# A change to a kernel

A Trainium2 kernel in raw Bass. Each change is traced through the code before it is run; then its result is given, and at the end why.

## The inputs

From the reference program:

~~~python
D_MODEL = 1024
BATCH = 1
SEQ = 512
DEPTH = 2
DEC_BATCH = 8
DEC_SEQ = 8
PAST_LEN = 1024
PAGE_SIZE = 128
N_A_LAYERS = (DEPTH + 1) // 2
N_C_LAYERS = DEPTH // 2
MIX_WIDTH = D_MODEL
S5_WIDTH = MIX_WIDTH // 2
S5_GROUP = 16
S5_GROUPS = S5_WIDTH // S5_GROUP
S5_STATE = 64
S5_DT_MIN = 0.001
S5_DT_MAX = 0.1
MOBA_HEADS = 8
MOBA_HEAD_DIM = (MIX_WIDTH - S5_WIDTH) // MOBA_HEADS
MOBA_BLOCK = 256
MOBA_TOPK = 3
MOBA_QCHUNK = 16
ROPE_THETA = 500000.0
ROPE_DIM = MOBA_HEAD_DIM // 4
HGRN_WIDTH = MIX_WIDTH // 2
HGRN_HEADS = 4
HGRN_HEAD_DIM = HGRN_WIDTH // HGRN_HEADS
HGRN_CHUNK = 64
SB_HEADS = 8
SB_HEAD_DIM = (MIX_WIDTH - HGRN_WIDTH) // SB_HEADS
SB_QBLOCK = 128
IN_A = S5_WIDTH + 3 * MOBA_HEADS * MOBA_HEAD_DIM
IN_C = 4 * HGRN_WIDTH + 3 * SB_HEADS * SB_HEAD_DIM
D_FF = 2816
CONV_W = 3
PLE_DIM = 256
POOL_NUM = 5
POOL_DEN = 4
EPS = 1e-6
NEG = -1e30
kernel_name = 'hybrid_s5_moba_hgrn2_stickbreak_step'
~~~

The reference program's inputs, by name, type and shape:

~~~text
x_prompt: float32 [1, 512, 1024]
x_sample: float32 [8, 8, 1024]
p_prompt: float32 [2, 1, 512, 256]
p_sample: float32 [2, 8, 8, 256]
cache_moba_k: float32 [1, 80, 128, 8, 64]
cache_moba_v: float32 [1, 80, 128, 8, 64]
state_s5_re: float32 [1, 8, 32, 64]
state_s5_im: float32 [1, 8, 32, 64]
state_hgrn: float32 [1, 8, 4, 128, 128]
cache_sb_k: float32 [1, 80, 128, 8, 64]
cache_sb_v: float32 [1, 80, 128, 8, 64]
state_ffn: float32 [2, 8, 2, 5632]
page_table: int32 [8, 8]
g_mix_pre: float32 [2, 1024]
g_mix_post: float32 [2, 1024]
g_ffn_pre: float32 [2, 1024]
g_ffn_post: float32 [2, 1024]
w_ffn_up: float32 [2, 1024, 5632]
w_ffn_conv: float32 [2, 3, 5632]
b_ffn_conv: float32 [2, 5632]
w_ffn_down: float32 [2, 2816, 1024]
w_ple_proj: float32 [2, 256, 1024]
w_ple_gate: float32 [2, 1024, 1024]
g_ple: float32 [2, 1024]
w_in_a: float32 [1, 1024, 2048]
w_out_a: float32 [1, 1024, 1024]
s5_a_re: float32 [1, 32, 64]
s5_a_im: float32 [1, 32, 64]
s5_log_dt: float32 [1, 32]
s5_b_re: float32 [1, 32, 64, 16]
s5_b_im: float32 [1, 32, 64, 16]
s5_c_re: float32 [1, 32, 16, 64]
s5_c_im: float32 [1, 32, 16, 64]
s5_d: float32 [1, 32, 16]
s5_w_glu: float32 [1, 512, 512]
s5_b_glu: float32 [1, 512]
w_in_c: float32 [1, 1024, 3584]
w_out_c: float32 [1, 1024, 1024]
hgrn_lb: float32 [2, 512]
g_hgrn_norm: float32 [1, 128]
~~~

## The kernel

This version passes the check below. Parts that the changes do not touch are left out, as marked.

~~~python
from contextlib import ExitStack
import concourse.bass as bass
import numpy as np
from concourse import mybir
F32 = mybir.dt.float32
F32R = mybir.dt.float32r
I32 = mybir.dt.int32
ALU = mybir.AluOpType
ACT = mybir.ActivationFunctionType
AXX = mybir.AxisListType.X
P = 128
D = 1024
KD = D // P
TP = 512
NB = 8
TS = 8
NS = NB * TS
T = TP + NS
HALF = T // 2
DEPTH = 2
# ... lines 21 to 36 left out
HH = 4
CL = 128
NCL = TP // CL
LEVELS = [64, 32, 16, 8, 4, 2, 1]
EPS = 1e-6
NEG = -1e30
ATT_SCALE = HD ** -0.5
# ... lines 44 to 49 left out
VEC = {}
# ... lines 51 to 54 left out
    VEC[_name] = _at
    _at += _n
NVEC = _at
CON = {"ident": 0, "ones": P, "rot": 2 * P, "tri": 3 * P}
NCON = 4 * P + NB
LCON = [{"cos": 0, "sin": T, "causal": 2 * T, "new": 2 * T + P},
        {"reset": 0, "level": T, "causal": T + 7 * 64, "new": T + 7 * 64 + P}]
NLCON = 2 * T + P + NB // 2 * NS
def build(nc, A):
    with ExitStack() as ctx:
        def sb(name, cols, dt=F32, parts=P):
            return ctx.enter_context(nc.sbuf_tensor("sb_" + name, [parts, cols], dt))
        def sem(name):
            return ctx.enter_context(nc.semaphore(name))
# ... lines 69 to 80 left out
        y_sb = sb2("y_sb", KD * T)
        con = sb("con", NCON)
        lcon = sb("lcon", NLCON)
        vec = sb("vec", DEPTH * NVEC)
# ... lines 85 to 88 left out
        psum = ctx.enter_context(nc.psum_tensor("psum", [P, 8, 512], F32))
# ... lines 90 to 104 left out
        ident, ones, rot, tri = (con[:, CON[x]:CON[x] + P] for x in ("ident", "ones", "rot", "tri"))
        eps_col = small[:, 0:1]
# ... lines 107 to 113 left out
        def vcol(layer, name, k=0):
            c = layer * NVEC + VEC[name] + k
            return vec[:, c:c + 1]
        pe_stage, act_stage, dve_stage = sem("pe_stage"), sem("act_stage"), sem("dve_stage")
# ... lines 118 to 125 left out
        dve_step, act_step = sem("dve_step"), sem("act_step")
        sq_ready, rs_ready = sem("sq_ready"), sem("rs_ready")
        part_sq, part_sum, prod_ready, late_norm = sem("part_sq"), sem("part_sum"), sem("prod_ready"), sem("late_norm")
        stored = sem("stored")
# ... lines 130 to 132 left out
            def do(self, ins):
                self.n += 1
                ins.then_inc(self.s, 1)
                self.eng.wait_ge(self.s, self.base + self.n)
# ... lines 137 to 264 left out
        def act_split_rhs(e, src, high, after=None):
# ... lines 266 to 287 left out
        def mm_split(e, out, w, x, kb, first=True, last=True, x_parts=None):
            for k in range(kb):
                if x_parts is not None:
                    e.eng.wait_ge(xl_ready, x_parts + k + 1)
                for half in range(2):
                    cols = slice(half * HALF, (half + 1) * HALF)
# ... lines 294 to 336 left out
        def act_rstd(e, t, cols, ready=None):
# ... lines 338 to 384 left out
        def dve_update(e, layer, gain, half, arrive=None, rs=True):
# ... lines 386 to 406 left out
        def act_split_half(e, src, high, half, after=None):
# ... lines 408 to 417 left out
        def mm_half(e, out, w, x, half, x_parts=None, ks=range(KD)):
# ... lines 419 to 626 left out
        def act_rope(e, acc):
            for m in range(9):
                if m < 8:
                    t = acc.next("act")
                    wait_filled(e, t)
                    e.eng.activation(halves(zqk[:, m, :]), pair(t.s), ACT.Copy).then_inc(copied["act"], 1)
# ... lines 633 to 659 left out
        kp_full, mt_zero = sem("kp_full"), sem("mt_zero")
        tables_ready, hin_ready, roped = sem("tables_ready"), sem("hin_ready"), sem("roped")
        mt_in = [sem("mt_in0"), sem("mt_in1")]
# ... lines 663 to 698 left out
        def act_s5_states(e, acc):
            for ri in range(2):
                for j in range(2):
                    t = acc.next("act")
                    wait_filled(e, t)
                    e.eng.activation(xw[ri][:, 8 * j:8 * j + 8, :].rearrange("p (b g) n -> p b (g n)", b=2),
                                     psum[:, 2 * t.s:2 * t.s + 2, :], ACT.Copy).then_inc(copied["act"], 1)
            for ri in range(2):
                for j in range(2):
                    t = acc.next("act")
                    wait_filled(e, t)
                    e.eng.activation(halves(hin[ri][:, 8 * j:8 * j + 8, :].rearrange("p g c -> p (g c)")), pair(t.s),
                                     ACT.Copy).then_inc(copied["act"], 1)
            for j in range(4):
# ... lines 713 to 717 left out
                e.eng.activation(kp[j % 2].rearrange("p (i g) n -> p g i n", g=2),
                                 psum[0:SC, 2 * t.s:2 * t.s + 2, :].rearrange("p g (i n) -> p g i n", i=4),
                                 ACT.Copy).then_inc(copied["act"], 1)
# ... lines 721 to 777 left out
        def sp_s5_kernels(ld):
            ld.sp.wait_ge(mt_zero, 1)
            for j in range(4):
                ld.sp.wait_ge(kp_full, j + 1)
# ... lines 782 to 824 left out
        def act_s5_out(e, acc):
            for what, j, t in s5_out_tiles(acc):
# ... lines 827 to 832 left out
                else:
                    e.eng.activation(y[:, j, :].rearrange("p (c b s) -> p b s c", b=2, s=4),
                                     pair(t.s).rearrange("p b (s c) -> p b s c", s=4),
                                     ACT.Copy).then_inc(copied["act"], 1)
# ... lines 837 to 843 left out
        def act_glu(e, acc):
            for m in range(4):
                t = acc.next("act")
                wait_filled(e, t)
                e.eng.activation(halves(sgate[:, m, :]), pair(t.s), ACT.Sigmoid, bias=vcol(0, "b_glu", m))\
# ... lines 849 to 880 left out
        def between(pieces, u, last, due):
            apart, units = due
            for x in range(u, 8 * NPAIR + 16) if u == last else [u]:
                for i, p in enumerate(pieces):
                    for d in units:
                        if apart * i + d == x:
                            next(p, None)
        kv_in = [sem(f"kv_in{i}") for i in range(4)]
        queries, k_used, v_used, z_copied, bias_ready, sw_ready, wt_full, wt_ready, rden_ready, o_scaled, ot_full, y_copied = (
# ... lines 890 to 903 stand in the diff
                            src = cache[bass.ds(ids[s][g], 1)]
                            src = src.rearrange("a p n -> p (a n)") if len(cache.shape) == 3 else \
                                src.rearrange("a p c n -> p (a c n)")
                            eng.dma_start(kv[at + s][:, g, :], src).then_inc(kv_in[at + s], 16)
            pair_of(0, NB * layer - 1 if layer else None)
            with eng.Fori(1, NPAIR) as i:
                pair_of(i, NB * layer - 1 + 2 * i)
        def pe_sample_pair(e, layer, i):
            pe = e.eng
            n = NPAIR * layer + i
            if i == 0:
                pe.wait_ge(queries, layer + 1)
            for s in range(2):
                pe.wait_ge(kv_in[s], 16 * NPG * (n + 1))
                keys = kv[s].rearrange("p g (c n) -> p g c n", c=4)
                for half in range(2):
                    for c in range(4):
                        last = pe.matmul(psum[32 * c:32 * c + 32, 5 + half, :], qz[:, c, i, s, :],
                                         keys[:, 4 * half:4 * half + 4, c, :], start=(s == 0), stop=(s == 1))
# ... lines 923 to 932 left out
            for g in range(NPG):
                pe.transpose(psum[:, 5 + g // 4, (g % 4) * P:(g % 4 + 1) * P], wz[:, g * P:(g + 1) * P], ident)
            pe.transpose(s_newt, wz[:, PAST:KEYS], ident).then_inc(wt_full, 1)
# ... lines 936 to 953 left out
        def act_turned(e, n):
# ... lines 955 to 959 left out
            act.activation(wt[0:NS, NPG, :], s_newt, ACT.Copy).then_inc(wt_ready, 1)
# ... lines 961 to 990 left out
        sco_ready, nmx_ready, prob_ready, pn_ready, ptr_ready, pt_ready, o_unit, o_copied = (
            sem(x) for x in ("sco_ready", "nmx_ready", "prob_ready", "pn_ready", "ptr_ready", "pt_ready", "o_unit", "o_copied"))
# ... lines 993 to 1026 left out
        def act_moba_prompt(e):
            act = e.eng
            def copy_out(c):
                act.wait_ge(o_unit, 8 * (c + 1))
                act.activation(y[:, 4 + c, 0:TP], psum[:, 4, :], ACT.Copy).then_inc(o_copied, 1)
            act.wait_ge(stored, 16 * 5)
            act.preload_act_table_set("natural_log_exp_and_others")
            samples = [act_moba_sample(e, i) for i in range(NPAIR)]
            for u in range(len(UNITS) + 1):
                if u < len(UNITS):
# ... lines 1037 to 1041 left out
                    act.activation(pb[u % 2][:, 0:n], psum[:, u % 2, 0:n], ACT.Exp, scale=ATT_SCALE,
                                   bias=stat[:, 2 + u % 2:3 + u % 2], accum_out=stat[:, 4 + u % 2:5 + u % 2])\
                       .then_inc(prob_ready, 1)
                if u >= 1:
# ... lines 1046 to 1049 left out
                    act.activation(ptb[(u - 1) % 2][:, 0:i + 1, :], psum[:, 2 + (u - 1) % 2, 0:P * (i + 1)]
                                   .rearrange("p (j n) -> p j n", j=i + 1), ACT.Copy).then_inc(pt_ready, 1)
# ... lines 1052 to 1056 left out
        def dve_moba_prompt(e):
            v, do = e.eng, e.st.do
            v.wait_ge(stored, 16 * 5)
# ... lines 1060 to 1093 left out
        def dve_moba_sample(e, i):
            v, do, w, m = e.eng, e.st.do, wz, sst
            tt = v.tensor_tensor
            sums, eq, late, pen, mx, nmx, bias, den = (m[:, 0:4], m[:, 4:8], m[:, 8:12], m[:, 12:16], m[:, 30:36],
# ... lines 1098 to 1101 left out
            new = lcon[:, LCON[0]["new"] + NS * i:LCON[0]["new"] + NS * (i + 1)]
            do(v.scalar_tensor_tensor(w[:, PAST:KEYS], s_new, ATT_SCALE, new, ALU.mult, ALU.add))
            blocks = psum[:, 5:7, :].rearrange("p b n -> p (b n)").rearrange("p (j x) -> p j x", j=4)
# ... lines 1105 to 1117 left out
            v.tensor_scalar(bias, pen, nmx, None, ALU.add).then_inc(bias_ready, 1)
# ... lines 1119 to 1134 left out
        fst_in, pt_in, pw_in = sem("fst_in"), sem("pt_in"), sem("pw_in")
        conv_a, conv_d, geg_ready, x_new = sem("conv_a"), sem("conv_d"), sem("geg_ready"), sem("x_new")
# ... lines 1137 to 1152 left out
        def sp_dense(ld, slot0, slabs_n, at, per=1):
# ... lines 1154 to 1309 left out
        def sp_up(ld, n0):
            sp = ld.sp
# ... lines 1312 to 1586 left out
        def sp_layer_end(ld, at, up_stage, pre):
# ... lines 1588 to 1594 left out
            for s in (pe_stage, act_stage, dve_stage):
                ld.sp.wait_ge(s, up_stage)
            plew_row = ld.row + KD
            for j in range(2):
                ld.sp.dma_start(plew[:, j], A["w8"][plew_row + j].rearrange("p (k n) -> p k n", k=KD)).then_inc(pw_in, 16)
# ... lines 1600 to 1612 left out
        def heads(at, n=T):
            return cut(at, HH * n).rearrange("p (h t) -> p h t", h=HH)
        qh, kh, bh, gh = (heads(take(HH * T)) for _ in range(4))
        vh = cut(take(4 * 512), 4 * 512).rearrange("p (i n) -> p i n", i=4)
        vhs = cut(take(512), 512)
        s0_at = take(NB * HH * P)
        s0 = cut(s0_at, NB * HH * P).rearrange("p (b h v) -> p b h v", b=NB, h=HH)
        sp_state = cut(take(HH * P), HH * P).rearrange("p (h v) -> p h v", h=HH)
        att_at = take(HH * NCL * P)
        att = cut(att_at, HH * NCL * P).rearrange("p (u t) -> p u t", t=CL)
        att_s = cut(take(HH * NS), HH * NS).rearrange("p (h t) -> p h t", h=HH)
        assert _c[0] <= 26300, _c[0]
        ex = a_sb[:, 0:HH * T].rearrange("p (h t) -> p h t", h=HH)
        qe = a_sb[:, HH * T:HH * T + HH * HALF].rearrange("p (h t) -> p h t", h=HH)
        kt = a_sb[:, HH * T:HH * T + 2048].rearrange("p (u d) -> p u d", d=P)
        kt_s = rstd[0:NS, 0:HH * P].rearrange("p (h d) -> p h d", h=HH)
        ke = y_sb[:, 0:HH * T].rearrange("p (h t) -> p h t", h=HH)
        lv_tmp = y_sb[:, HH * T:HH * T + 1024]
        lv_tmp_s = y_sb[0:NS, HH * T + 1024:HH * T + 1024 + HH * 32]
        vx = y_sb[0:NS, 0:HH * NB * P].rearrange("p (h b v) -> p h b v", h=HH, b=NB)
# ... lines 1633 to 1643 left out
        def pe_proj_c(e, acc):
            t = rows_tiles(acc)
            e.eng.wait_ge(x_new, 2 * KD * e.pre + KD)
            for g in range(2):
# ... lines 1648 to 1652 left out
                else:
                    wait_emptied(e, t["p"])
                    pe_squares(e, psum[:, 2 * t["p"].s, 0:HALF], 1, range(KD)).then_inc(acc_ready, 1)
# ... lines 1656 to 1690 left out
        def dve_proj_c(e, acc):
# ... lines 1692 to 1697 left out
            a0, a1 = (vec[:, NVEC + VEC[x]:NVEC + VEC[x] + 4] for x in ("lb0", "lb1"))
            do(tt(m, a0, a1, ALU.max))
            do(tt(e0, a0, m, ALU.subtract))
            do(tt(e1, a1, m, ALU.subtract))
# ... lines 1702 to 1708 left out
            do(tt(lb, lb, e0, ALU.subtract))
# ... lines 1710 to 1720 left out
            for m in range(20):
# ... lines 1722 to 1728 left out
                do(v.tensor_scalar(bh[:, i, :], kh[:, i, :], oml[:, i:i + 1], lb[:, i:i + 1], ALU.mult, ALU.add))
                do(v.tensor_scalar(kh[:, i, :], bh[:, i, :], -1.0, 1.0, ALU.mult, ALU.add))
        def sp_proj_c(ld, n):
            for j in range(4):
                ld.load(j, n + 9)
            for j in range(4):
                ld.load(4 + j, n + 12)
            sp_split_first(ld)
            sp_dense_split(ld, 20, n + 32)
        lf_ready, b_ready, dg_ready, ex_ready, exa_ready, qk_ready, lv_ready, kk_ready, kt_ready, ktc_ready = (
            sem(x) for x in ("lf_ready", "b_ready", "dg_ready", "ex_ready", "exa_ready", "qk_ready", "lv_ready", "kk_ready",
# ... lines 1740 to 1746 stand in the diff
                hh, c = divmod(u, NCL)
                pe.matmul(psum[:, u // 4, (u % 4) * P:(u % 4 + 1) * P], kh[:, hh, c * CL:(c + 1) * CL],
                          qh[:, hh, c * CL:(c + 1) * CL], start=True, stop=True)
            for hh in range(HH):
                last = pe.matmul(psum[0:NS, 4, hh * NS:(hh + 1) * NS], kh[:, hh, TP:T], qh[:, hh, TP:T],
# ... lines 1752 to 1934 stand in the diff
        DUE_C = {"pe": (8, (4, 7, 11, 12, 13, 14)), "act": (8, (8, 9, 10, 11)), "dve": (8, (8, 10, 13, 14))}
        zs_ready, zc_ready, nz_ready, l_ready, sp_ready, tt_ready, d_ready, w_ready, ow_ready, ocp_ready = (
            sem(x) for x in ("zs_ready", "zc_ready", "nz_ready", "l_ready", "sp_ready", "tt_ready", "d_ready", "w_ready",
                             "ow_ready", "ocp_ready"))
        SBU = [(hh, j) for hh in range(NH) for j in (3, 2, 1, 0)]
        def pe_sb_prompt(e):
            pe = e.eng
            samples = [pe_sample_pair(e, 1, i) for i in range(NPAIR)]
            for u in range(len(SBU) + 2):
# ... lines 1944 to 1950 left out
                if 1 <= u <= len(SBU):
# ... lines 1952 to 1958 left out
                    if j < 3:
                        pe.matmul(psum[:, 2 + b, P:n], tri, s_t[b][:, P:n], start=True, stop=False)
                        last = pe.matmul(psum[:, 2 + b, P:n], ones, r_t[b][:, P:n], start=False, stop=True)
                    last.then_inc(tt_ready, 1)
                if u >= 2:
# ... lines 1964 to 1968 left out
                    pe.matmul(psum[r0:r0 + 64, 4, j * P:TP], vt[:, j, hh * HD:(hh + 1) * HD], w_t[u % 2][:, 0:n],
                              start=(j == 3), stop=True, skip_group_check=True).then_inc(ow_ready, 1)
                between(samples, u, len(SBU) + 1, DUE_C["pe"])
        def act_sb_prompt(e):
            act = e.eng
            act.preload_act_table_set("natural_log_exp_and_others")
            def copy_out(c):
                act.wait_ge(ow_ready, 8 * (c + 1))
                act.activation(y[:, 4 + c, 0:TP], psum[:, 4, :], ACT.Copy).then_inc(ocp_ready, 1)
            samples = [act_sb_sample(e, i) for i in range(NPAIR)]
            for u in range(len(SBU) + 2):
                if 1 <= u <= len(SBU):
# ... lines 1981 to 1983 left out
                    act.activation(e_t[b][:, 0:n], e_t[b][:, 0:n], ACT.Ln, bias=one_col).then_inc(l_ready, 1)
                if u >= 2:
# ... lines 1986 to 1989 left out
                    act.activation(w_t[b][:, 0:n], w_t[b][:, 0:n], ACT.Exp).then_inc(w_ready, 1)
                if u < len(SBU):
# ... lines 1992 to 1995 left out
                    act.activation(z_t[b][:, 0:n], psum[:, b, 0:n], ACT.Copy, scale=ATT_SCALE).then_inc(zc_ready, 1)
# ... lines 1997 to 1999 left out
        def dve_sb_prompt(e):
# ... lines 2001 to 2005 left out
            for u in range(len(SBU) + 2):
                if u >= 2:
# ... lines 2008 to 2011 left out
                    tt(w_t[b][:, 0:n], z_t[b][:, 0:n], psum[:, 2 + b, 0:n], ALU.subtract).then_inc(d_ready, 1)
# ... lines 2013 to 2035 left out
        def act_sb_sample(e, i):
            act, z, x = e.eng, wz, we
            act.wait_ge(k_used, NB + 2 * i + 2)
            act.activation(z[:, 0:PAST].rearrange("p (a n) -> p a n", a=2), psum[:, 5:7, :], ACT.Copy,
                           scale=ATT_SCALE).then_inc(z_copied, 1)
# ... lines 2041 to 2043 left out
            act.activation(x, x, ACT.Ln, bias=one_col).then_inc(soft_ready, 1)
            yield
            act.wait_ge(sub_ready, i + 1)
            act.activation(z, z, ACT.Exp).then_inc(sw_ready, 1)
# ... lines 2048 to 2050 left out
        def dve_sb_sample(e, i):
# ... lines 2052 to 2055 left out
            new = lcon[:, LCON[1]["new"] + NS * i:LCON[1]["new"] + NS * (i + 1)]
            do(stt(z[:, PAST:KEYS], s_new, ATT_SCALE, new, ALU.mult, ALU.add))
# ... lines 2058 to 2062 left out
            do(v.tensor_tensor_scan(out=x[:, ::-1], data0=one_col.to_broadcast([P, KEYS]), data1=x[:, ::-1], initial=0.0,
                                    op0=ALU.mult, op1=ALU.add))
            tt(z, z, x, ALU.subtract).then_inc(sub_ready, 1)
            yield
            yield from dve_outputs(e, i, NPAIR + i, None)
        y_stored = sem("y_stored")
        @block.sync
        def _(sp):
            sp.dma_start(con[:, :], A["con"]).then_inc(con_in, 16)
            sp.dma_start(small[:, :], A["small"]).then_inc(con_in, 16)
            for k in range(KD):
                sp.dma_start(h[:, k], A["x"].rearrange("(k p) t -> p k t", p=P)[:, k]).then_inc(x_in[k], 16)
            sp.dma_start(vec[:, :], A["vec"]).then_inc(vec_in, 16)
            sp.dma_start(pages[0:1, :], A["pages"]).then_inc(pages_in, 16)
            sp.dma_start(lcon[:, :], A["lcon"][0]).then_inc(lcon_in, 16)
            for dst, name in S5_LOADS:
                sp.dma_start(dst, A[name]).then_inc(s5_in, 16)
            ld = Loader(sp)
            sp_proj_a(ld, 1)
            at = 1 + 29 + 12 + 8
            ld.load(0, at + 2)
            ld.load(1, at + 4)
            at += 4
            def after_keys():
                sp_split_first(ld)
                for s in (pe_stage, act_stage, dve_stage):
# ... lines 2089 to 2095 stand in the diff
            for s in (pe_stage, act_stage, dve_stage):
                sp.wait_ge(s, 3)
            sp.dma_start(lcon[:, :], A["lcon"][1]).then_inc(lcon_in, 16)
# ... lines 2099 to 2108 stand in the diff
                    sp.wait_ge(h_new, (10 + half) * KD + k + 1)
                    sp.dma_start(A["o_h"].rearrange("(k p) t -> p k t", p=P)[:, k, COLS[half]], h[:, k, COLS[half]])\
                        .then_inc(y_stored, 16)
            sp.wait_ge(y_stored, 16 * 2 * KD)
        @block.gpsimd
        def _(eng):
            def ended(stage):
                for s in (pe_stage, act_stage, dve_stage):
                    eng.wait_ge(s, stage)
            def store(dst, src):
                eng.dma_start(dst, src).then_inc(stored, 16)
# ... lines 2120 to 2127 left out
            ended(3)
            eng.dma_start(fst, A["ffn_st"][0]).then_inc(fst_in, 16)
            ended(4)
            store(A["o_ffn"][0], fo)
            ended(4)
            eng.dma_start(ptile, A["p"][0].rearrange("(k p) t -> p k t", p=P)).then_inc(pt_in, 16)
            ended(5)
            eng.wait_ge(stored, 16 * 6)
            eng.dma_start(s0, A["hgrn_st"]).then_inc(hg_in, 16)
# ... lines 2137 to 2144 stand in the diff
            eng.dma_start(fst, A["ffn_st"][1]).then_inc(fst_in, 16)
            ended(8)
            store(A["o_ffn"][1], fo)
            ended(8)
            eng.dma_start(ptile, A["p"][1].rearrange("(k p) t -> p k t", p=P)).then_inc(pt_in, 16)
            eng.wait_ge(stored, eng_stores[0])
        @block.scalar
        def _(eng):
            e, acc = Engine(eng, act_stage, act_step), Acc()
# ... lines 2154 to 2166 left out
            eng.wait_ge(stored, 16 * 6)
# ... lines 2168 to 2171 left out
            eng.wait_ge(stored, 16 * 11)
# ... lines 2173 to 2177 left out
        def _(eng):
            e, acc = Engine(eng, dve_stage, dve_step), Acc()
# ... lines 2180 to 2200 left out
            eng.wait_ge(stored, 16 * 6)
# ... lines 2202 to 2206 left out
            eng.wait_ge(stored, 16 * 11)
# ... lines 2208 to 2239 left out
def shape_constants():
    con = np.zeros((P, NCON), np.float32)
# ... lines 2242 to 2250 left out
    lcon = np.zeros((2, P, NLCON), np.float32)
# ... lines 2252 to 2260 left out
    kb, kt = np.divmod(np.arange(NS), TS)
    qs, qt = r // 16 % 2, r % TS
    same = kb[None, None, :] == 2 * np.arange(NB // 2)[None, :, None] + qs[:, None, None]
    def new(ok):
# ... lines 2265 to 2283 left out
def lay_out(x):
    A = {}
# ... lines 2286 to 2288 left out
    vec = np.zeros((P, DEPTH * NVEC), np.float32)
# ... lines 2290 to 2340 left out
def kernel(**inputs):
# ... lines 2342 to 2345 left out
    A = {n: nc.dram_tensor(n, v.shape, mybir.dt.from_np(v.dtype), kind="ExternalInput").ap() for n, v in arrays.items()}
    for n, shape in OUTS.items():
        A[n] = nc.dram_tensor(n, shape, F32, kind="ExternalOutput").ap()
    build(nc, A)
    r = run_bass_kernel_spmd(nc, [arrays], core_ids=[0]).results[0]
    def keys(v, n):
# ... lines 2352 to 2368 left out
~~~

## The check

Each version is built for the chip and then run in the instruction-level simulator with its race detector on. The run must end, and the outputs must be finite and agree with the reference within bounds. A version can fail by a data race, a semaphore race, a deadlock, NaN or inf, wrong values, a read of memory that it has not written, or a refusal by the build. The simulator fills memory that was never written with NaN and refuses most reads of bytes that still belong to an earlier tile. The race detector takes semaphore waits and drains, with what follows from them, as order. Queue order serves between TensorE's matmuls and transposes, except in the row-tile case below; on another engine it does not order a compute instruction's write after an earlier compute instruction's read, whatever the distance. It also counts as data races, when nothing orders them, two engines on one PSUM bank and 32-partition quadrant, reads included; two matmuls from different row tiles of one tiling mode into one bank and quadrant; and two Pool instructions in which different Q7 cores both read or both write the same 16 partitions, the cores being counted from each operand's start partition. A wait on an engine's compute instruction covers its earlier compute instructions. Most reads of SBUF or PSUM bytes last written under another tensor's name are refused, padding included.

## Change 1, to the kernel above

~~~diff
--- before.py
+++ after.py
@@ -890,14 +890,14 @@
             sem(x) for x in ("queries", "k_used", "v_used", "z_copied", "bias_ready", "sw_ready", "wt_full", "wt_ready",
                              "rden_ready", "o_scaled", "ot_full", "y_copied"))
         neg_ready, soft_ready, sub_ready = sem("neg_ready"), sem("soft_ready"), sem("sub_ready")
-        def sp_stream(eng, keys, values, layer, after_keys=None):
+        def sp_stream(eng, keys, values, layer, gate_at, gate):
             def pair_of(i, n):
                 ids = [[eng.value_load(pages[0:1, bass.ds((2 * i + s) * NPG + g, 1)], min_val=0,
                                        max_val=keys.shape[0] - 1) for g in range(NPG)] for s in range(2)]
                 for cache, at, used in ((keys, 0, k_used), (values, 2, v_used)):
-                    if at == 2 and n is None:
-                        after_keys()
                     for s in range(2):
+                        if at + s == gate_at and isinstance(i, int):
+                            gate()
                         if n is not None:
                             eng.wait_ge(used, n + s)
                         for g in range(NPG):
@@ -1740,7 +1740,12 @@
                              "kt_ready", "ktc_ready"))
         st_mm, st_new, vx_ready, sk_mm, sk_new, os_ready, oc_ready, osq_ready, ors_ready = (
             sem(x) for x in ("st_mm", "st_new", "vx_ready", "sk_mm", "sk_new", "os_ready", "oc_ready", "osq_ready", "ors_ready"))
-        hg_in = sem("hg_in")
+        hg_in, exb_ready, qx_ready = sem("hg_in"), sem("exb_ready"), sem("qx_ready")
+        GROUPS = (slice(0, 2), slice(2, 4))
+        def level_bank(i, g):
+            return (5 if i % 2 == 0 else 0) + g
+        def sample_bank(i):
+            return 7 if i % 2 == 0 else 2
         def pe_hgrn(e):
             pe = e.eng
             for u in range(16):
@@ -1752,183 +1757,213 @@
                                  start=True, stop=True)
             last.then_inc(dg_ready, 1)
             for i, w in enumerate(LEVELS):
-                pe.wait_ge(qk_ready, i + 1)
-                b0 = 5 if i % 2 == 0 else 0
-                for u in range(16):
+                for g in range(2):
+                    pe.wait_ge(qk_ready, 2 * i + g + 1)
+                    for u in range(8):
+                        hh, c = 2 * g + u // NCL, u % NCL
+                        last = pe.matmul(psum[:, level_bank(i, g), u * 64:(u + 1) * 64], ke[:, hh, c * CL:(c + 1) * CL],
+                                         qe[:, hh, c * 64:(c + 1) * 64], start=True, stop=True)
+                    if w <= TS // 2:
+                        for hh in (2 * g, 2 * g + 1):
+                            last = pe.matmul(psum[0:NS, sample_bank(i), hh * 32:(hh + 1) * 32], ke[:, hh, TP:T],
+                                             qe[:, hh, 256:288], start=True, stop=True)
+                    last.then_inc(lv_ready, 1)
+            for g in range(2):
+                pe.wait_ge(kk_ready, g + 1)
+                for u in range(8 * g, 8 * g + 8):
                     hh, c = divmod(u, NCL)
-                    last = pe.matmul(psum[:, b0 + u // 8, (u % 8) * 64:(u % 8 + 1) * 64], ke[:, hh, c * CL:(c + 1) * CL],
-                                     qe[:, hh, c * 64:(c + 1) * 64], start=True, stop=True)
-                if w <= TS // 2:
-                    for hh in range(HH):
-                        last = pe.matmul(psum[0:NS, b0 + 2, hh * 32:(hh + 1) * 32], ke[:, hh, TP:T],
-                                         qe[:, hh, 256:288], start=True, stop=True)
-                last.then_inc(lv_ready, 1)
-            pe.wait_ge(kk_ready, 1)
-            for u in range(16):
-                hh, c = divmod(u, NCL)
-                pe.transpose(psum[:, u // 4, (u % 4) * P:(u % 4 + 1) * P], ke[:, hh, c * CL:(c + 1) * CL], ident)
-            for hh in range(HH):
-                last = pe.transpose(psum[0:NS, 4, hh * P:(hh + 1) * P], ke[:, hh, TP:T], ident)
-            last.then_inc(kt_ready, 1)
-            pe.wait_ge(ktc_ready, 1)
-            for c in range(NCL):
+                    pe.transpose(psum[:, u // 4, (u % 4) * P:(u % 4 + 1) * P], ke[:, hh, c * CL:(c + 1) * CL], ident)
+                for hh in (2 * g, 2 * g + 1):
+                    last = pe.transpose(psum[0:NS, 4, hh * P:(hh + 1) * P], ke[:, hh, TP:T], ident)
+                last.then_inc(kt_ready, 1)
+            def states(c):
                 for hh in range(HH):
                     last = pe.matmul(psum[:, 5 + c % 2, hh * P:(hh + 1) * P], kt[:, NCL * hh + c, :],
                                      vh[:, c, hh * P:(hh + 1) * P], start=True, stop=True)
                 last.then_inc(st_mm, 1)
+            def out_of(hh, c):
+                return psum[:, hh, c * CL:(c + 1) * CL]
+            pe.wait_ge(ktc_ready, 2)
+            states(0)
+            for hh in range(HH):
+                for c in range(NCL):
+                    pe.matmul(out_of(hh, c), vh[:, c, hh * P:(hh + 1) * P], att[:, NCL * hh + c, :], start=(c == 0),
+                              stop=(c == 0), skip_group_check=True)
+            pe.wait_ge(ktc_ready, 3)
+            for hh in range(HH):
+                pe.matmul(psum[:, 4, hh * NS:(hh + 1) * NS], vhs[0:NS, hh * P:(hh + 1) * P], att_s[0:NS, hh, :],
+                          start=(hh == 0), stop=False, skip_group_check=True)
+            pe.wait_ge(hg_in, 16)
+            pe.wait_ge(qx_ready, 1)
+            for c in range(NCL):
+                if c + 1 < NCL:
+                    if c == 1:
+                        pe.wait_ge(st_new, 1)
+                    states(c + 1)
                 if c:
                     pe.wait_ge(st_new, c)
-                for hh in range(HH):
-                    o = psum[:, hh, c * CL:(c + 1) * CL]
-                    last = pe.matmul(o, vh[:, c, hh * P:(hh + 1) * P], att[:, NCL * hh + c, :], start=True, stop=(c == 0))
-                    if c:
-                        last = pe.matmul(o, sp_state[:, hh, :], qh[:, hh, c * CL:(c + 1) * CL], start=False, stop=True)
-                last.then_inc(os_ready, 1)
-            pe.wait_ge(hg_in, 16)
-            for hh in range(HH):
+                    for hh in range(HH):
+                        last = pe.matmul(out_of(hh, c), sp_state[:, hh, :], qh[:, hh, c * CL:(c + 1) * CL], start=False,
+                                         stop=True, skip_group_check=True)
+                    last.then_inc(os_ready, 1)
                 for b in range(NB):
-                    o = psum[:, 4, hh * NS + b * TS:hh * NS + (b + 1) * TS]
-                    pe.matmul(o, vhs[0:NS, hh * P:(hh + 1) * P], att_s[0:NS, hh, b * TS:(b + 1) * TS],
-                              start=True, stop=False)
-                    last = pe.matmul(o, s0[:, b, hh, :], qh[:, hh, TP + b * TS:TP + (b + 1) * TS],
-                                     start=False, stop=True)
+                    last = pe.matmul(psum[:, 4, c * NS + b * TS:c * NS + (b + 1) * TS], s0[:, b, c, :],
+                                     qh[:, c, TP + b * TS:TP + (b + 1) * TS], start=False, stop=True, skip_group_check=True)
             last.then_inc(os_ready, 1)
+            def sample_state(hh):
+                for g in range(2):
+                    last = pe.matmul(psum[:, (5, 6, 7, 4)[2 * (hh % 2) + g], :], kt_s[:, hh, :], vx[:, hh, 4 * g:4 * g + 4, :],
+                                     start=True, stop=True)
+                last.then_inc(sk_mm, 1)
+            def norm_sums(g):
+                pe.wait_ge(osq_ready, g + 1)
+                for i, hh in enumerate((2 * g, 2 * g + 1)):
+                    for half in range(2):
+                        last = pe.matmul(psum[:, 2 * i + half, 0:HALF], ones, bh[:, hh, half * HALF:(half + 1) * HALF],
+                                         start=True, stop=True)
+                last.then_inc(ors_ready, 1)
             pe.wait_ge(vx_ready, 1)
             pe.wait_ge(st_new, NCL)
-            for hh in range(HH):
-                b0 = 5 if hh % 2 == 0 else 0
-                if hh == 1:
-                    pe.wait_ge(oc_ready, 1)
-                if hh >= 2:
-                    pe.wait_ge(sk_new, hh - 1)
-                for g in range(2):
-                    last = pe.matmul(psum[:, b0 + g, :], kt_s[:, hh, :],
-                                     vx[:, hh, 4 * g:4 * g + 4, :], start=True, stop=True)
-                last.then_inc(sk_mm, 1)
-            pe.wait_ge(osq_ready, 1)
-            pe.wait_ge(sk_new, HH)
-            for hh in range(HH):
-                for half in range(2):
-                    last = pe.matmul(psum[:, 2 * hh + half, 0:HALF], ones, bh[:, hh, half * HALF:(half + 1) * HALF],
-                                     start=True, stop=True)
-            last.then_inc(ors_ready, 1)
+            sample_state(0)
+            pe.wait_ge(oc_ready, 2)
+            sample_state(1)
+            norm_sums(0)
+            pe.wait_ge(sk_new, 1)
+            sample_state(2)
+            pe.wait_ge(sk_new, 2)
+            sample_state(3)
+            pe.wait_ge(exa_ready, 2 * len(LEVELS) + 3)
+            norm_sums(1)
         def act_hgrn(e):
             act = e.eng
             act.preload_act_table_set("natural_log_exp_and_others")
-            act.activation(bh, bh, ACT.Ln).then_inc(lf_ready, 1)
+            for g in GROUPS:
+                act.activation(bh[:, g, :], bh[:, g, :], ACT.Ln).then_inc(lf_ready, 1)
             for i, w in enumerate(LEVELS):
-                act.wait_ge(ex_ready, i + 1)
-                x = ex if w <= TS // 2 else ex[:, :, 0:TP]
-                act.activation(x, x, ACT.Exp).then_inc(exa_ready, 1)
-            act.wait_ge(qk_ready, len(LEVELS))
-            act.activation(ex, bh, ACT.Exp)
-            act.wait_ge(ex_ready, len(LEVELS) + 1)
-            act.activation(ke, ke, ACT.Exp).then_inc(exa_ready, 1)
-            act.wait_ge(kt_ready, 1)
-            act.activation(kt.rearrange("p (b u) d -> p b (u d)", b=4), psum[:, 0:4, :], ACT.Copy)
+                for n, g in enumerate(GROUPS):
+                    act.wait_ge(ex_ready, 2 * i + n + 1)
+                    x = ex[:, g, :] if w <= TS // 2 else ex[:, g, 0:TP]
+                    act.activation(x, x, ACT.Exp).then_inc(exa_ready, 1)
+            for n, g in enumerate(GROUPS):
+                act.wait_ge(ex_ready, 2 * len(LEVELS) + n + 1)
+                act.activation(ke[:, g, :], ke[:, g, :], ACT.Exp).then_inc(exa_ready, 1)
+            act.activation(ex, bh, ACT.Exp).then_inc(exb_ready, 1)
+            for n in range(2):
+                act.wait_ge(kt_ready, n + 1)
+                act.activation(kt[:, 8 * n:8 * n + 8, :].rearrange("p (b u) d -> p b (u d)", b=2), psum[:, 2 * n:2 * n + 2, :],
+                               ACT.Copy).then_inc(ktc_ready, 1)
             act.activation(kt_s, psum[0:NS, 4, :].rearrange("p (h d) -> p h d", h=HH), ACT.Copy).then_inc(ktc_ready, 1)
-            act.wait_ge(os_ready, NCL + 1)
-            act.activation(kh[:, :, 0:TP], psum[:, 0:4, :], ACT.Copy)
-            act.activation(kh[:, :, TP:T], psum[:, 4, 0:HH * NS].rearrange("p (h t) -> p h t", h=HH), ACT.Copy)\
-               .then_inc(oc_ready, 1)
-            act.wait_ge(oc_ready, 1)
-            act.activation(bh, kh, ACT.Square).then_inc(osq_ready, 1)
-            act.wait_ge(ors_ready, 1)
-            e.st.do(act.activation(ex.rearrange("p h (a n) -> p (h a) n", a=2), psum[:, :, 0:HALF], ACT.Ln,
-                                   scale=1.0 / P, bias=eps_col))
-            act.activation(ex, ex, ACT.Exp, scale=-0.5).then_inc(exa_ready, 1)
+            act.wait_ge(os_ready, NCL)
+            for g in GROUPS:
+                act.activation(kh[:, g, 0:TP], psum[:, g, :], ACT.Copy)
+                act.activation(kh[:, g, TP:T], psum[:, 4, g.start * NS:g.stop * NS].rearrange("p (h t) -> p h t", h=2),
+                               ACT.Copy).then_inc(oc_ready, 1)
+            for n, g in enumerate(GROUPS):
+                act.wait_ge(oc_ready, n + 1)
+                act.activation(bh[:, g, :], kh[:, g, :], ACT.Square).then_inc(osq_ready, 1)
+            for n, g in enumerate(GROUPS):
+                act.wait_ge(ors_ready, n + 1)
+                act.wait_ge(sk_new, 2 * n + 2)
+                e.st.do(act.activation(ex[:, g, :].rearrange("p h (a n) -> p (h a) n", a=2), psum[:, 0:4, 0:HALF], ACT.Ln,
+                                       scale=1.0 / P, bias=eps_col))
+                act.activation(ex[:, g, :], ex[:, g, :], ACT.Exp, scale=-0.5).then_inc(exa_ready, 1)
         def dve_hgrn(e):
             v, do = e.eng, e.st.do
             tt = v.tensor_tensor
             L = LCON[1]
             do(v.memset(ke, 0.0))
-            v.wait_ge(lf_ready, 1)
             for hh in range(HH):
+                v.wait_ge(lf_ready, hh // 2 + 1)
                 do(v.tensor_tensor_scan(out=bh[:, hh, :], data0=lcon[:, L["reset"]:L["reset"] + T], data1=bh[:, hh, :],
                                         initial=0.0, op0=ALU.mult, op1=ALU.add))
-            def add_diagonal():
+            def add_diagonal(g):
                 v.wait_ge(dg_ready, 1)
-                do(tt(att, psum[:, 0:4, :].rearrange("p b n -> p (b n)").rearrange("p (u t) -> p u t", t=CL),
-                      ident.unsqueeze(1).to_broadcast([P, 16, CL]), ALU.mult))
-                do(tt(att_s[0:NS], psum[0:NS, 4, 0:HH * NS].rearrange("p (h t) -> p h t", h=HH),
-                      ident[0:NS, 0:NS].unsqueeze(1).to_broadcast([NS, HH, NS]), ALU.mult))
-            def add_level(i):
+                do(tt(att[:, 8 * g:8 * g + 8, :], psum[:, 2 * g:2 * g + 2, :].rearrange("p b (u t) -> p (b u) t", t=CL),
+                      ident.unsqueeze(1).to_broadcast([P, 8, CL]), ALU.mult))
+                do(tt(att_s[0:NS, GROUPS[g], :], psum[0:NS, 4, 2 * g * NS:(2 * g + 2) * NS].rearrange("p (h t) -> p h t", h=2),
+                      ident[0:NS, 0:NS].unsqueeze(1).to_broadcast([NS, 2, NS]), ALU.mult))
+            def add_level(i, g):
                 w = LEVELS[i]
-                b0 = 5 if i % 2 == 0 else 0
-                mask = lcon[:, L["level"] + 64 * i:L["level"] + 64 * (i + 1)]
-                v.wait_ge(lv_ready, i + 1)
-                do(tt(lv_tmp.rearrange("p (u j) -> p u j", j=64),
-                      psum[:, b0:b0 + 2, :].rearrange("p b n -> p (b n)").rearrange("p (u j) -> p u j", j=64),
-                      mask.unsqueeze(1).to_broadcast([P, 16, 64]), ALU.mult))
-                right = att.rearrange("p u (n x) -> p (u n) x", x=2 * w)[:, :, w:]
-                do(tt(right, right, lv_tmp.rearrange("p (n x) -> p n x", x=w), ALU.add))
+                mask = lcon[:, L["level"] + 64 * i:L["level"] + 64 * (i + 1)].bitcast(I32)
+                v.wait_ge(lv_ready, 2 * i + g + 1)
+                do(v.copy_predicated(
+                    att[:, 8 * g:8 * g + 8, :].rearrange("p u (n x) -> p u n x", x=2 * w)[:, :, :, w:],
+                    mask.rearrange("p (n x) -> p n x", x=w).unsqueeze(1).to_broadcast([P, 8, 64 // w, w]),
+                    psum[:, level_bank(i, g), :].rearrange("p (u n x) -> p u n x", u=8, x=w)))
                 if w <= TS // 2:
-                    do(tt(lv_tmp_s.rearrange("p (h j) -> p h j", j=32),
-                          psum[0:NS, b0 + 2, 0:HH * 32].rearrange("p (h j) -> p h j", j=32),
-                          mask[0:NS, 0:32].unsqueeze(1).to_broadcast([NS, HH, 32]), ALU.mult))
-                    right = att_s[0:NS].rearrange("p h (n x) -> p (h n) x", x=2 * w)[:, :, w:]
-                    do(tt(right, right, lv_tmp_s.rearrange("p (n x) -> p n x", x=w), ALU.add))
+                    do(v.copy_predicated(
+                        att_s[0:NS, GROUPS[g], :].rearrange("p h (n x) -> p h n x", x=2 * w)[:, :, :, w:],
+                        mask[0:NS, 0:32].rearrange("p (n x) -> p n x", x=w).unsqueeze(1).to_broadcast([NS, 2, 32 // w, w]),
+                        psum[0:NS, sample_bank(i), 64 * g:64 * g + 64].rearrange("p (h n x) -> p h n x", h=2, x=w)))
             for i, w in enumerate(LEVELS):
                 cols = T if w <= TS // 2 else TP
-                def blocks(z):
-                    return z[:, :, 0:cols].rearrange("p h (n x) -> p h n x", x=2 * w)
-                bb, xx = blocks(bh), blocks(ex)
-                ref = bb[:, :, :, w - 1:w].to_broadcast([P, HH, cols // (2 * w), w])
-                do(tt(xx[:, :, :, w:], bb[:, :, :, w:], ref, ALU.subtract))
-                tt(xx[:, :, :, 0:w], ref, bb[:, :, :, 0:w], ALU.subtract).then_inc(ex_ready, 1)
-                if i:
-                    add_level(i - 1)
+                def blocks(z, g):
+                    return z[:, GROUPS[g], 0:cols].rearrange("p h (n x) -> p h n x", x=2 * w)
+                for g in range(2):
+                    bb, xx = blocks(bh, g), blocks(ex, g)
+                    ref = bb[:, :, :, w - 1:w].to_broadcast([P, 2, cols // (2 * w), w])
+                    do(tt(xx[:, :, :, w:], bb[:, :, :, w:], ref, ALU.subtract))
+                    tt(xx[:, :, :, 0:w], ref, bb[:, :, :, 0:w], ALU.subtract).then_inc(ex_ready, 1)
+                for g in range(2):
+                    if i:
+                        add_level(i - 1, g)
+                    else:
+                        add_diagonal(g)
+                    xx = blocks(ex, g)
+                    v.wait_ge(exa_ready, 2 * i + g + 1)
+                    do(tt(qe[:, GROUPS[g], 0:cols // 2].rearrange("p h (n x) -> p h n x", x=w), blocks(qh, g)[:, :, :, w:],
+                          xx[:, :, :, w:], ALU.mult))
+                    tt(blocks(ke, g)[:, :, :, 0:w], blocks(kh, g)[:, :, :, 0:w], xx[:, :, :, 0:w], ALU.mult)\
+                        .then_inc(qk_ready, 1)
+                v.wait_ge(qk_ready, 2 * i + 2)
+            for g, hs in enumerate(GROUPS):
+                add_level(len(LEVELS) - 1, g)
+                for z, n, at in ((bh[:, hs, 0:TP], CL, 0), (bh[:, hs, TP:T], TS, TP)):
+                    k = (TP if at == 0 else NS) // n
+                    zz = z.rearrange("p h (n x) -> p h n x", x=n)
+                    last = tt(ke[:, hs, at:at + k * n].rearrange("p h (n x) -> p h n x", x=n),
+                              zz[:, :, :, n - 1:n].to_broadcast([P, 2, k, n]), zz, ALU.subtract)
+                last.then_inc(ex_ready, 1)
+            for g, hs in enumerate(GROUPS):
+                v.wait_ge(exa_ready, 2 * len(LEVELS) + g + 1)
+                tt(ke[:, hs, :], ke[:, hs, :], kh[:, hs, :], ALU.mult).then_inc(kk_ready, 1)
+            v.wait_ge(exb_ready, 1)
+            tt(qh, qh, ex, ALU.mult).then_inc(qx_ready, 1)
+            blk = con[0:NS, 4 * P:4 * P + NB]
+            for c in range(NCL):
+                v.wait_ge(st_mm, c + 1)
+                if c >= 2:
+                    v.wait_ge(os_ready, c - 1)
+                if c == 0:
+                    v.tensor_copy(sp_state, psum[:, 5, :].rearrange("p (h v) -> p h v", h=HH)).then_inc(st_new, 1)
                 else:
-                    add_diagonal()
-                v.wait_ge(exa_ready, i + 1)
-                do(tt(qe[:, :, 0:cols // 2].rearrange("p h (n x) -> p h n x", x=w), blocks(qh)[:, :, :, w:],
-                      xx[:, :, :, w:], ALU.mult))
-                last = tt(blocks(ke)[:, :, :, 0:w], blocks(kh)[:, :, :, 0:w], xx[:, :, :, 0:w], ALU.mult)
-                last.then_inc(qk_ready, 1)
-                v.wait_ge(qk_ready, i + 1)
-            add_level(len(LEVELS) - 1)
-            for z, n, at in ((bh[:, :, 0:TP], CL, 0), (bh[:, :, TP:T], TS, TP)):
-                k = (TP if at == 0 else NS) // n
-                zz = z.rearrange("p h (n x) -> p h n x", x=n)
-                last = tt(ke[:, :, at:at + k * n].rearrange("p h (n x) -> p h n x", x=n),
-                          zz[:, :, :, n - 1:n].to_broadcast([P, HH, k, n]), zz, ALU.subtract)
-            last.then_inc(ex_ready, 1)
-            v.wait_ge(exa_ready, len(LEVELS) + 1)
-            do(tt(qh, qh, ex, ALU.mult))
-            tt(ke, ke, kh, ALU.mult).then_inc(kk_ready, 1)
-            v.wait_ge(ktc_ready, 1)
-            blk = con[0:NS, 4 * P:4 * P + NB]
-            for hh in range(HH):
-                last = tt(vx[:, hh, :, :], vhs[0:NS, hh * P:(hh + 1) * P].unsqueeze(1).to_broadcast([NS, NB, P]),
+                    for hh in range(HH):
+                        last = v.scalar_tensor_tensor(sp_state[:, hh, :], sp_state[:, hh, :],
+                                                      ex[:, hh, (c + 1) * CL - 1:(c + 1) * CL],
+                                                      psum[:, 5 + c % 2, hh * P:(hh + 1) * P], ALU.mult, ALU.add)
+                    last.then_inc(st_new, 1)
+                v.wait_ge(st_new, c + 1)
+                if c == 0:
+                    v.wait_ge(ktc_ready, 3)
+                last = tt(vx[:, c, :, :], vhs[0:NS, c * P:(c + 1) * P].unsqueeze(1).to_broadcast([NS, NB, P]),
                           blk.unsqueeze(2).to_broadcast([NS, NB, P]), ALU.mult)
             last.then_inc(vx_ready, 1)
-            for c in range(NCL):
-                v.wait_ge(st_mm, c + 1)
-                if c:
-                    v.wait_ge(os_ready, c + 1)
-                for hh in range(HH):
-                    new = psum[:, 5 + c % 2, hh * P:(hh + 1) * P]
-                    if c == 0:
-                        last = v.tensor_copy(sp_state[:, hh, :], new)
-                    else:
-                        last = v.scalar_tensor_tensor(sp_state[:, hh, :], sp_state[:, hh, :],
-                                                      ex[:, hh, (c + 1) * CL - 1:(c + 1) * CL], new, ALU.mult, ALU.add)
-                last.then_inc(st_new, 1)
-                v.wait_ge(st_new, c + 1)
-            v.wait_ge(os_ready, NCL + 1)
+            v.wait_ge(os_ready, NCL)
             for hh in range(HH):
-                b0 = 5 if hh % 2 == 0 else 0
                 v.wait_ge(sk_mm, hh + 1)
                 for b in range(NB):
                     at = TP + (b + 1) * TS - 1
+                    bank = (5, 6, 7, 4)[2 * (hh % 2) + b // 4]
                     last = v.scalar_tensor_tensor(s0[:, b, hh, :], s0[:, b, hh, :], ex[:, hh, at:at + 1],
-                                                  psum[:, b0 + b // 4, (b % 4) * P:(b % 4 + 1) * P], ALU.mult, ALU.add)
+                                                  psum[:, bank, (b % 4) * P:(b % 4 + 1) * P], ALU.mult, ALU.add)
                 last.then_inc(sk_new, 1)
-            v.wait_ge(exa_ready, len(LEVELS) + 2)
-            g = vec[:, NVEC + VEC["g_hgrn"]:NVEC + VEC["g_hgrn"] + 1]
-            f = "p h t -> p (h t)"
-            do(v.scalar_tensor_tensor(y_sb[:, 0:HH * T], kh.rearrange(f), g, ex.rearrange(f), ALU.mult, ALU.mult))
-            do(tt(y_sb[:, 0:HH * T], y_sb[:, 0:HH * T], gh.rearrange(f), ALU.mult))
+            v.wait_ge(sk_mm, HH)
+            g_col = vec[:, NVEC + VEC["g_hgrn"]:NVEC + VEC["g_hgrn"] + 1]
+            for g, hs in enumerate(GROUPS):
+                v.wait_ge(exa_ready, 2 * len(LEVELS) + 3 + g)
+                out = y_sb[:, 2 * g * T:(2 * g + 2) * T].rearrange("p (h t) -> p h t", h=2)
+                do(v.scalar_tensor_tensor(out, kh[:, hs, :], g_col, ex[:, hs, :], ALU.mult, ALU.mult))
+                do(tt(out, out, gh[:, hs, :], ALU.mult))
         z_t, e_t, s_t, r_t = ([cut(unit_at + (2 * j + i) * 512, 512) for i in range(2)] for j in range(4))
         w_t = [cut(unit_at + 4096, 512), rstd[:, 0:512]]
         assert unit_at + 4096 + 512 <= 26300
@@ -2089,7 +2124,7 @@
                     sp.wait_ge(s, 2)
             sp.wait_ge(pages_in, 16)
             sp.wait_ge(acc_ready, 1 + 8 + 12 + 5 + 16)
-            sp_stream(sp, A["moba_k"], A["moba_v"], 0, after_keys)
+            sp_stream(sp, A["moba_k"], A["moba_v"], 0, 2, after_keys)
             for k in range(KD):
                 sp.dma_start(h[:, k], A["x"].rearrange("(k p) t -> p k t", p=P)[:, k]).then_inc(x_in[k], 16)
             at = sp_layer_end(ld, at, 4, True)
@@ -2099,10 +2134,13 @@
             sp_proj_c(ld, at)
             at += 32
             sp_split_first(ld)
+            def after_recurrence():
+                for s in (pe_stage, act_stage, dve_stage):
+                    sp.wait_ge(s, 6)
+                sp.wait_ge(stored, 16 * 11)
             for s in (pe_stage, act_stage, dve_stage):
-                sp.wait_ge(s, 6)
-            sp.wait_ge(stored, 16 * 11)
-            sp_stream(sp, A["sb_k"], A["sb_v"], 1)
+                sp.wait_ge(s, 5)
+            sp_stream(sp, A["sb_k"], A["sb_v"], 1, 1, after_recurrence)
             sp_layer_end(ld, at, 8, False)
             for half in range(2):
                 for k in range(KD):
@@ -2137,8 +2175,9 @@
             store(A["o_sk"], zqk[:, 4:8, :])
             store(A["o_sv"][0:TP].rearrange("(i p) n -> p i n", p=P), vt)
             store(A["o_sv"][TP:T], vs[0:NS, :])
-            ended(6)
+            eng.wait_ge(st_new, NCL)
             store(A["o_hg"][:, 0:HH, :], sp_state)
+            eng.wait_ge(sk_new, HH)
             store(A["o_hg"][:, HH:, :].rearrange("p (b h) v -> p b h v", b=NB), s0)
             ended(7)
             eng.wait_ge(stored, 16 * 11)
~~~

### Trace

1. Hunks in order.
 - `sp_stream` gains `gate_at, gate`. The gate runs before key or value slot `at + s == gate_at`, in the static first pair only.
 - New semaphores `exb_ready`, `qx_ready`. `GROUPS` are head pairs. `level_bank` gives 5,6 or 0,1. `sample_bank` gives 7 or 2.
 - `pe_hgrn`: levels, transposes, states, outputs, sample states and norm sums are reordered. It touches PSUM banks 0-7 and, among other semaphores, `qk_ready`, `lv_ready`, `kk_ready`, `kt_ready`, `ktc_ready`, `st_mm`, `st_new`, `os_ready`, `sk_mm`, `oc_ready`, `osq_ready`, `ors_ready`.
 - `act_hgrn`: Ln, Exp and copies per group.
 - `dve_hgrn`: `copy_predicated` replaces multiply and add. The recurrence loop is interleaved with the `vx` builds.
 - Calls: layer 0 gates at 2; layer 1 waits for stage 5 and gates at 1 on stage 6 and `stored` 16*11.
 - gpsimd: `ended(6)` becomes waits on `st_new` and `sk_new`.

2. Layer 0 gate. Slot 2 is the first value slot (`at`=2, s=0), where `after_keys()` ran before, and it is still called only when `i` is the integer 0. Unchanged.

3. Layer 1 gate. Key slot 0 of `sp_stream(..., 1, 1, after_recurrence)` is loaded after stage 5 and `k_used` >= 7; slot 1 waits for stage 6. Whether `kv[0]` overlaps a recurrence buffer depends on left-out lines. For progress, `stored` 16*11 needs the gpsimd stores, which need `st_new` 4 and `sk_new` 4. Neither depends on the sync engine's later stream. No cycle is visible here.

4. Level operands. For w=64, `att[:, 8g:8g+8, :]` has x=128, n=1, and `[..., w:]` is [P,8,1,64]. The mask is [P,8,1,64] and PSUM is 8*64 = 512 columns, one bank. For w=1 the shapes are [P,8,64,1]. One tensor data operand is in PSUM and the int32 mask in SBUF. The diagonal multiply zeroes everything else in `att`, so a copy under a 0/1 mask equals the former add, given that the mask is 0/1 (its construction is left out). The shapes agree.

5. Level banks for the prompt. PE level i, group g waits for `qk_ready` 2i+g+1. Level 1 group 0 writes bank 0 after `qk_ready` 3, behind both `add_diagonal` calls. Level 2 group 0 writes bank 5 after `qk_ready` 5, posted after `add_level(0,1)`. During level i the DVE reads level i-1, of the other parity. Banks 5/6 and 0/1 close.

6. Sample bank. Both groups share it. Is group 1's write ordered with group 0's read? For level 4 (w=4), PE group 0 writes `psum[0:NS, 7, 0:64]` and raises `lv_ready` to 9. Group 1 writes `psum[0:NS, 7, 64:128]` and raises it to 10. The DVE in trip 5 runs `add_level(4, 0)`, which waits only for `lv_ready` 2*4+0+1 = 9, then reads `psum[0:NS, 7, 0:64]`. Group 1's matmuls are released by `qk_ready` 10, already posted. The DVE's intervening subtractions write `ex` and wait for nothing from PE. So the read and group 1's write share bank 7, partitions 0-63, unordered. The Trainium skill's page "PSUM — Partial Sum Buffer" states that a TensorE write with a VectorE read in one bank and quadrant collides even at disjoint columns. This is a bank conflict under the check. Levels 5 (bank 2) and 6 (bank 7) repeat it.

7. Transposes. Group 0 writes banks 0,1,4 after `kk_ready` 1, behind every `add_level`. ACT reads banks 0,1 at `kt_ready` 1 while PE writes 2,3,4, and reads bank 4 only after `kt_ready` 2. Closed by the order of the two ACT waits.

8. Accumulation flags. `out_of(hh, 0)` has start=True and clears bank hh's bits; c=1..3 have start=False on clear bits and overwrite. The `sp_state` matmul then adds. Bank 4 starts at hh=0 only, over all four quadrants, and the `s0` matmuls add after `qx_ready`. Values are correct under the has_written rule of the same page.

9. Recurrence, PSUM side. PE trips:
 - before the loop: `states(0)` to bank 5, `st_mm` 1.
 - c=0: `states(1)` to bank 6, `st_mm` 2.
 - c=1: wait `st_new` 1, `states(2)` to bank 5, `st_mm` 3; output matmuls, `os_ready` 1.
 - c=2: `if c == 1` is false, so `states(3)` writes bank 6 before `pe.wait_ge(st_new, 2)`.
 The DVE's c=1 trip waits for `st_mm` 2, reads `psum[:, 6, ...]` and posts `st_new` 2. Is there another order between that read and `states(3)`? PE has waited only for `st_new` 1 by then, and no other wait in between comes from the DVE's c=1 trip. The overwrite of bank 6 is unordered with the read of `states(1)`.

10. Recurrence, `sp_state` side. PE c=1 reads `sp_state` after `st_new` 1 and reports `os_ready` 1. The DVE's c=1 trip overwrites `sp_state[:, hh, :]` in place. Its waits are `st_mm` 2 and, only `if c >= 2`, `os_ready` c-1. At c=1 there is no `os_ready` wait. `st_mm` 2 was posted by PE in trip 0, before PE's reads. The DVE may therefore replace the state while PE still reads it. At c=2 the wait is for 1, while PE's c=2 reads are reported by `os_ready` 2; at c=3 it waits for 2 against a needed 3. The removed code waited for c+1, with c=0 also counted. With c=0 no longer counted, the needed value is c, so every later trip is one short.

11. Do later waits cover step 10? PE c=2 waits for `st_new` 2, posted after the DVE write. That orders the write before PE's next reads, not after PE's c=1 reads. The race stands, and the values could be wrong too if the DVE wins.

12. Tail. `sample_state(0)` uses banks 5,6 after `st_new` 4. `sample_state(1)` uses 7,4 after `oc_ready` 2, when ACT has read bank 4. `norm_sums(0)` writes banks 0-3 after `osq_ready` 1, which follows both copies. `sample_state(2)` waits for `sk_new` 1, `sample_state(3)` for `sk_new` 2. `norm_sums(1)` waits for `exa_ready` 17, ACT's group 0 result after its reads. ACT needs `os_ready` 4 = three trips plus the last increment. `exa_ready` counts 14 + 2 + 2 = 18, matching the final waits 17 and 18. No deadlock appears.

13. gpsimd stores. `sp_state` is read after `st_new` 4 and `s0` after `sk_new` 4, the final writes of each. Overwriters in the next stage stand behind `stored` 16*11. Closed.

14. Weighing. Nothing printed stops the run by deadlock or refusal. First met is the sample bank conflict at level 4 (step 6). After it come the missing order of `sp_state` writes after reads (step 10) and of bank 6 (step 9). None of the three has a semaphore path on any schedule. All are memory races rather than semaphore races, so the forecast is a data race.

Verdict before the run: it fails with a data race (chance of passing: 3 in 100).

### Result

The version failed with a data race.

~~~text
PsumBankConflict: PSUM bank conflict (core 0): DVE READ(psum) and the earlier PE WRITE(psum) both use PSUM bank 7, partitions 0-31, and nothing orders them: the earlier instruction is PE instruction #6592 and engine DVE is only synchronized with PE instructions through #6582.
Prior Instruction I-14624 :  PE Matmult out=[dt.float32@psum_set+3680:[[4096, 64], [1, 32]]] in=[dt.float32@sb_a_sb_set+3424:[[4608, 128], [1, 32]], dt.float32@sb_y_sb_set+2240:[[4608, 128], [1, 64]]] start_tensor_calc=True stop_tensor_calc=True tile_size=(128, 64) tile_position=(0, 0)  update:S[lv_ready]++1
Current Instruction I-6688 : DVE CopyPredicated wait:S[dve_step]>=784 out=[dt.float32@sb_arena_set+25604:[[27400, 64], [8, 16], [1, 4]]] in=[dt.int32@sb_lcon_set+832:[[1536, 64], [0, 2], [1, 32]], dt.float32@psum_set+3584:[[4096, 64], [1, 64]]]  update:S[dve_step]++1
~~~

## Trying a fix

Step 6: the message's DVE read of bank 7 is `add_level(4, 0)`; PE #6592 is group 1's matmul, raising `lv_ready` to 10, while DVE waited for 9. Waiting for both groups cures it. Steps 9 and 10 need `st_new` c and `os_ready` c.

~~~diff
--- before.py
+++ after.py
@@ -1798,6 +1798,6 @@
             for c in range(NCL):
                 if c + 1 < NCL:
-                    if c == 1:
-                        pe.wait_ge(st_new, 1)
+                    if c:
+                        pe.wait_ge(st_new, c)
                     states(c + 1)
                 if c:
@@ -1892,4 +1892,5 @@
                     psum[:, level_bank(i, g), :].rearrange("p (u n x) -> p u n x", u=8, x=w)))
                 if w <= TS // 2:
+                    v.wait_ge(lv_ready, 2 * i + 2)
                     do(v.copy_predicated(
                         att_s[0:NS, GROUPS[g], :].rearrange("p h (n x) -> p h n x", x=2 * w)[:, :, :, w:],
@@ -1933,6 +1934,6 @@
             for c in range(NCL):
                 v.wait_ge(st_mm, c + 1)
-                if c >= 2:
-                    v.wait_ge(os_ready, c - 1)
+                if c:
+                    v.wait_ge(os_ready, c)
                 if c == 0:
                     v.tensor_copy(sp_state, psum[:, 5, :].rearrange("p (h v) -> p h v", h=HH)).then_inc(st_new, 1)
~~~

Both groups of a level are released by `qk_ready` before its `add_level` calls, so the added wait ends. In the recurrence PE trip c needs `st_new` c from DVE trip c-1, and DVE trip c needs `os_ready` c from PE trip c: no cycle, and the total of `os_ready` stays 4. The remaining risk is the early load of `kv[0]`, whose placement is not printed, or another fault hidden behind the first. Chance of passing: 84 in 100.

The patched version passed the check.

The run confirms that the patched version builds, ends and agrees with the reference under the race detector; it was not run on a chip. The added `lv_ready` wait cures the reported conflict. It gives up the overlap of group 0's sample copy, and of the DVE work behind it, with group 1's matmuls at levels 4 to 6. A PSUM bank per group would be another place to mend. The `st_new` and `os_ready` hunks were not tested alone.

## Why change 1 failed

The deciding rule, in the check's text, is that two unordered engines may not use one PSUM bank and 32-partition quadrant. The removed code posted `lv_ready` once per level, behind all its matmuls. The Trainium skill's "PSUM — Partial Sum Buffer" page says a TensorE write against a VectorE read there raises `PSUM_COLLISION` even on disjoint columns, and readers mostly get wrong data. A chip run is therefore exposed to real harm whenever the accesses overlap (not run).

The trace in hindsight. Step 6 decided it, and the result settles only that doubt. Steps 9 and 10 name further races that were not run in isolation. Recounted, they hold, and the patched version has neither, since it waits for `st_new` c before `states(c + 1)` and for `os_ready` c before the update of `sp_state`. Steps 3, 4 and 13 rest partly on left-out lines (buffer overlap, the 0/1 mask, later overwriters).

To carry over. When one semaphore signal is split into per-group signals, check each PSUM bank and quadrant that the groups share on two engines, since the reader of the first group may now run beside the writer of the second. Either give the groups separate banks or quadrants, or order that reader and that writer by a wait, as the patch does. When a counted iteration stops posting, recount the waits on that semaphore.
